# A change to a kernel

A Trainium2 kernel in Tile. Each change is traced through the code before it is run; then its result is given, and at the end why.

## The reference

~~~python
import jax, jax.numpy as jnp
from jax import lax
import numpy as np
D_MODEL = 1024
BATCH = 1
SEQ = 2048
DEPTH = 2
CHUNK = 64
PLE_DIM = 256
N_A = DEPTH // 2
N_B = DEPTH - N_A
POOL_WINDOWS = (2, 4, 8, 16)
N_POOL_GROUPS = len(POOL_WINDOWS)
POOL_GROUP_DIM = D_MODEL // N_POOL_GROUPS
POOL_WMAX = max(POOL_WINDOWS)
SB_HEADS = 16
SB_HEAD_DIM = D_MODEL // SB_HEADS
SB_SCALE = SB_HEAD_DIM ** -0.5
Q_BLOCK = 128
EPS = 1e-6
kernel_name = "yoco_pool_stickbreaking_hybrid"
def rms_norm(x, g):
    xf = x.astype(jnp.float32)
    y = xf * lax.rsqrt(jnp.mean(xf * xf, axis=-1, keepdims=True) + EPS)
    return (y * g.astype(jnp.float32)).astype(x.dtype)
def pool_mixer(h, w_in, w_group, scale, w_out):
    B, S, _ = h.shape
    u, z = jnp.split(h @ w_in, 2, axis=-1)
    u = u.reshape(B, S, N_POOL_GROUPS, POOL_GROUP_DIM)
    uf = u.astype(jnp.float32)
    cs = jnp.cumsum(uf, axis=1)
    cs_ext = jnp.pad(cs, ((0, 0), (POOL_WMAX, 0), (0, 0), (0, 0)))
    pos1 = jnp.arange(1, S + 1)
    means = []
    for g, w in enumerate(POOL_WINDOWS):
        lo = cs_ext[:, POOL_WMAX - w: POOL_WMAX - w + S, g]
        cnt = jnp.minimum(pos1, w).astype(jnp.float32)[None, :, None]
        means.append((cs[:, :, g] - lo) / cnt)
    pooled = (jnp.stack(means, axis=2) - uf).astype(h.dtype)
    mixed = jnp.einsum('bsgc,gcd->bsgd', pooled, w_group).reshape(B, S, D_MODEL) * scale
    return (mixed * jax.nn.silu(z)) @ w_out
def split_heads(t):
    B, S, _ = t.shape
    return t.reshape(B, S, SB_HEADS, SB_HEAD_DIM).transpose(0, 2, 1, 3)
def stick_breaking_attention(q, k, v):
    S = q.shape[2]
    outs = []
    for blk in range(S // Q_BLOCK):
        t0 = blk * Q_BLOCK
        L = t0 + Q_BLOCK
        logits = jnp.einsum('bhtd,bhsd->bhts', q[:, :, t0:L], k[:, :, :L]).astype(jnp.float32) * SB_SCALE
        t_idx = t0 + jnp.arange(Q_BLOCK)[:, None]
        s_idx = jnp.arange(L)[None, :]
        mask = s_idx < t_idx
        log_keep = jnp.where(mask, jax.nn.log_sigmoid(-logits), 0.0)
        later = lax.cumsum(log_keep, axis=log_keep.ndim - 1, reverse=True) - log_keep
        log_a = jax.nn.log_sigmoid(logits) + later
        a = jnp.where(mask, jnp.exp(log_a), 0.0)
        outs.append(jnp.einsum('bhts,bhsd->bhtd', a.astype(v.dtype), v[:, :, :L]))
    return jnp.concatenate(outs, axis=2)
def setup_inputs(seed: int = 0) -> dict:
    key = jax.random.key(seed)
    ks = jax.random.split(key, 20)
    D, C = D_MODEL, POOL_GROUP_DIM
    f32 = jnp.float32
    def nrm(k, shape, fan_in, gain=1.0):
        return jax.random.normal(k, shape, f32) * (gain * fan_in ** -0.5)
    def gain(k, shape):
        return 1.0 + 0.05 * jax.random.normal(k, shape, f32)
    return {
        "x": jax.random.normal(ks[0], (BATCH, SEQ, D), f32),
        "p": jax.random.normal(ks[1], (DEPTH, BATCH, SEQ, PLE_DIM), f32),
        "a_norm": gain(ks[2], (N_A, D)),
        "a_w_in": nrm(ks[3], (N_A, D, 2 * D), D),
        "a_w_group": nrm(ks[4], (N_A, N_POOL_GROUPS, C, C), C),
        "a_scale": gain(ks[5], (N_A, D)),
        "a_w_out": nrm(ks[6], (N_A, D, D), D, 0.5),
        "kv_norm": gain(ks[7], (D,)),
        "w_kv": nrm(ks[8], (D, 2 * D), D),
        "k_norm": gain(ks[9], (SB_HEAD_DIM,)),
        "b_norm": gain(ks[10], (N_B, D)),
        "b_w_in": nrm(ks[11], (N_B, D, 2 * D), D),
        "b_q_norm": gain(ks[12], (N_B, SB_HEAD_DIM)),
        "b_w_out": nrm(ks[13], (N_B, D, D), D, 0.5),
        "ple_w": nrm(ks[14], (DEPTH, PLE_DIM, D), PLE_DIM, 0.5),
        "ple_gate_w": nrm(ks[15], (DEPTH, D, D), D),
    }
def reference(x, p, a_norm, a_w_in, a_w_group, a_scale, a_w_out, kv_norm, w_kv, k_norm,
              b_norm, b_w_in, b_q_norm, b_w_out, ple_w, ple_gate_w):
    B, S, _ = x.shape
    k_sh = v_sh = None
    for i in range(DEPTH):
        if i < N_A:
            h = rms_norm(x, a_norm[i])
            x = x + pool_mixer(h, a_w_in[i], a_w_group[i], a_scale[i], a_w_out[i])
        else:
            j = i - N_A
            if j == 0:
                kv_in = rms_norm(x, kv_norm)
                k_all, v_all = jnp.split(kv_in @ w_kv, 2, axis=-1)
                k_sh = rms_norm(split_heads(k_all), k_norm)
                v_sh = split_heads(v_all)
            h = rms_norm(x, b_norm[j])
            q, z = jnp.split(h @ b_w_in[j], 2, axis=-1)
            q = rms_norm(split_heads(q), b_q_norm[j])
            o = stick_breaking_attention(q, k_sh, v_sh)
            o = o.transpose(0, 2, 1, 3).reshape(B, S, D_MODEL)
            x = x + (o * jax.nn.silu(z)) @ b_w_out[j]
        x = x + (p[i] @ ple_w[i]) * jax.nn.sigmoid(x @ ple_gate_w[i])
    return x
_drawn_inputs = setup_inputs
def setup_inputs(seed=0):
    import zlib
    import numpy as np
    out = dict(_drawn_inputs(seed))
    spreads = {}
    factors = {'a_norm': 3.169,
     'a_scale': 4.426,
     'kv_norm': 6.002,
     'k_norm': 8.0,
     'b_norm': 5.954,
     'b_q_norm': 8.0}
    for name, (base, spread) in spreads.items():
        noise = np.random.default_rng([zlib.crc32(name.encode()), seed]).standard_normal(out[name].shape)
        drawn = base * np.exp(spread * noise) if base else spread * noise
        out[name] = __import__('jax').numpy.asarray(drawn.astype(out[name].dtype))
    for name, factor in factors.items():
        out[name] = (out[name] * factor).astype(out[name].dtype)
    return out
~~~

## The kernel

This version passes the check below. Parts that the changes do not touch are left out, as marked.

~~~python
from contextlib import ExitStack
import concourse.bass as bass
import concourse.tile as tile
from concourse import mybir
from concourse._compat import with_exitstack
from concourse.masks import make_identity
F32 = mybir.dt.float32
F32R = mybir.dt.float32r
AF = mybir.ActivationFunctionType
ALU = mybir.AluOpType
AX = mybir.AxisListType
P = 128
D = 1024
S = 2048
KT = D // P
NH = 16
HD = 64
PLE = 256
W5 = 512
NSUB = S // W5
EPS = 1e-6
WIN = (2, 4, 8, 16)
HALO = 16
def f(ap):
    return ap.bitcast(F32)
@with_exitstack
def trunk_kernel(ctx, tc, x, p, a_norm, a_w_in, a_w_group, a_scale, a_w_out, kv_norm, w_kv,
                 k_norm, b_norm, b_w_in, b_q_norm, b_w_out, ple_w, ple_gate_w, out):
    nc = tc.nc
    V, A, G, T = nc.vector, nc.scalar, nc.gpsimd, nc.tensor
    cp = ctx.enter_context(tc.tile_pool(name="cp", bufs=1))
    dram = ctx.enter_context(tc.tile_pool(name="dram", bufs=1, space=bass.MemoryType.DRAM))
# ... lines 33 to 44 left out
    gains = cp.tile([P, 3 * KT], F32, name="gains")
    g_s, g_b, g_kv = (gains[:, i * KT : (i + 1) * KT] for i in range(3))
    gqk = cp.tile([P, 1], F32, name="gqk")
# ... lines 48 to 54 stand in the diff
    vd = [[dram.tile([8, P, 4, P], F32, name=f"vd{s}_{b}") for b in range(2)] for s in range(NSUB)]
    ve = [[dram.tile([4, W5], F32, name=f"ve{s}_{b}") for b in range(2)] for s in range(NSUB)]
# ... lines 57 to 62 left out
    def rsqrt_mean(out_ap, ss, n, pool, tag):
        w = ss.shape[-1]
# ... lines 65 to 74 stand in the diff
        for k0 in range(0, kts, kk):
            state["u"] += 1
            pr = wpairs[state["u"] % 2].tile([P, 2, kk, n], F32R, tag="wpair", name="wpair")
            units.append(pr)
# ... lines 79 to 89 stand in the diff
                state["w"] += 1
                (G if state["w"] % 3 else V).tensor_tensor(out=pr[:, 1], in0=raw, in1=f(pr[:, 0]), op=ALU.subtract)
# ... lines 92 to 97 left out
            if kept is not None:
                d = split_once[kept, c0, k0] = dram.tile([P, 2, kk, n], F32, name=f"{kept}_{c0}_{k0}")
# ... lines 100 to 116 stand in the diff
                state["w"] += 1
# ... lines 118 to 125 stand in the diff
                                       op0=ALU.mult, op1=ALU.subtract)
        return units
    def wst(units, kt, hl, c0, n=P):
        kk = units[0].shape[2]
        return units[kt // kk][:, hl, kt % kk, c0 : c0 + n]
    def product(pss_, units, acts, c0s, order=None, beside=(), begin=True, end=True):
        beside = iter(beside)
        order = order or range(len(acts))
        for kt in order:
            for ps, c0 in zip(pss_, c0s):
                T.matmul(ps, wst(units, kt, 0, c0), acts[kt][:, 0], start=(begin and kt == order[0]), stop=False)
                T.matmul(ps, wst(units, kt, 0, c0), acts[kt][:, 1], start=False, stop=False)
                T.matmul(ps, wst(units, kt, 1, c0), acts[kt][:, 0], start=False,
                         stop=(end and kt == order[-1]))
            next(beside, None)
# ... lines 141 to 147 stand in the diff
        return act.tile([P, 2, W5], F32R, tag="act", name=nm)
    def load_q(c, h):
        qa = io.tile([P, W5], F32R, tag="io", name="qa")
        qb = io.tile([P, W5], F32R, tag="io", name="qb")
        rows = qd[c][h // 2][h % 2 * HD : (h % 2 + 1) * HD]
# ... lines 153 to 156 left out
    def load_k(kc, h):
        kk = io.tile([P, W5], F32R, tag="io", name="kk")
        rows = kd[kc][h // 2][h % 2 * HD : (h % 2 + 1) * HD]
        for l in range(2):
            nc.sync.dma_start(out=f(kk)[l * HD : (l + 1) * HD], in_=rows[:, l])
        return kk
    def load_v(kc, h):
        vv = io.tile([P, 4, P], F32R, tag="io", name="vv")
        nc.sync.dma_start(out=f(vv), in_=vd[kc][h // 8][h % 8])
        return vv
    def stored(src):
        units = []
        for u in [src[:, 0], src[:, 1]] if len(src.shape) == 5 else [src]:
            pr = wboth.tile([P, 2, u.shape[2], P], F32R, tag="wpair", name="wpair")
            nc.sync.dma_start(out=f(pr), in_=u)
            units.append(pr)
# ... lines 173 to 181 stand in the diff
        def dense():
            state["d"] += 1
            return (psd if state["d"] % 3 else psboth).tile([P, W5], F32, tag="psd", name="psd")
# ... lines 185 to 192 left out
        def bcast(r, nm, rb=None):
            ps = turned()
            for j in range(4):
                ins = T.transpose(ps[:, j, :], r[:, j : j + 1].to_broadcast([P, P]), ident)
# ... lines 197 to 209 stand in the diff
                late.pop(0)()
        chunk = [{"zs": {}, "m": {}, "fold": {}} for _ in range(NSUB)]
        def load_x(s, q):
            xs = chunk[s].setdefault("xs", [])
            xs.append([])
            for jp in range(2):
                xin = io.tile([P, 2, 2 * P], F32, tag="io", name="xin")
                t0 = s * W5 + jp * 2 * P
                ins = nc.sync.dma_start(
                    out=xin, in_=x[0, t0 : t0 + 2 * P, q * 2 * P : (q + 1) * 2 * P].rearrange("(j q) n -> q j n", q=P))
                if s:
                    tc.keep_in_program_order(ins)
                xs[q].append(xin)
# ... lines 223 to 260 left out
        def load_first(g):
            srcr = a_w_in[0].rearrange("(k q) n -> q k n", q=P)
# ... lines 263 to 275 stand in the diff
                    A.activation(out=pr[:, 0, j], in_=raw[:, j], func=AF.Identity, scale=ga))
                V.scalar_tensor_tensor(out=pr[:, 1, j], in0=raw[:, j], scalar=ga, in1=f(pr[:, 0, j]),
# ... lines 278 to 306 left out
                def load(raw=raw, p0=p0):
                    nc.sync.dma_start(
                        out=raw.rearrange("q e (k n) -> q (e k) n", k=2),
                        in_=a_w_in[0].rearrange("(k q) n -> q k n", q=P)[:, p0 : p0 + 4, g * 256 : (g + 1) * 256])
                load()
            return raws, wg
        def fold(g, raws, wg):
# ... lines 314 to 323 left out
            def mapped(i):
                ps = dense()
                for e in range(2):
                    n = 0
                    for ct in range(2):
                        ks = slice((2 * ct + e) * P, (2 * ct + e + 1) * P)
                        for wh, gh in ((0, 0), (0, 1), (1, 0)):
                            T.matmul(ps[:, e * 256 : (e + 1) * 256], wts[i][:, wh, ks], wg[0][:, gh, ct, :],
# ... lines 332 to 338 stand in the diff
                    V.scalar_tensor_tensor(out=pr[:, 1, e], in0=ps[:, e * 256 : (e + 1) * 256], scalar=ga,
                                           in1=f(pr[:, 0, e]), op0=ALU.mult, op1=ALU.subtract)
# ... lines 341 to 366 left out
                V.tensor_tensor(out=zr, in0=pss2[k], in1=ck["rb"], op=ALU.mult)
# ... lines 368 to 377 left out
                ub = t2.tile([P, HALO + W5], F32, tag="ub", name="ub", bufs=2)
                G.tensor_copy(out=ub[:, 0:HALO], in_=halo[o][s % 2])
                V.tensor_tensor(out=ub[:, HALO:], in0=pss2[k], in1=ck["rb"], op=ALU.mult)
# ... lines 381 to 383 left out
                    nx = t2.tile([P, HALO + W5], F32, tag="us", name="us", bufs=2)
# ... lines 385 to 402 left out
        def whole(prs, nm, place=None):
            ts = []
            for pr in prs:
                ts.append((place or tmp)(nm))
                G.tensor_tensor(out=ts[-1], in0=f(pr[:, 0]), in1=f(pr[:, 1]), op=ALU.add)
            return ts
# ... lines 409 to 431 left out
        def load_p(s):
            pin = [io.tile([P, 2, PLE], F32, tag="io", name="pin") for _ in range(2)]
# ... lines 434 to 444 left out
            chunk[s]["p"] = col
        def run_g(s, b, wg, wl):
# ... lines 447 to 456 stand in the diff
                A.activation(out=sgs[k], in_=pss2[k], func=AF.Sigmoid)
            for k in range(2):
                V.tensor_tensor(out=sgs[k], in0=pls[k], in1=sgs[k], op=ALU.mult)
                V.tensor_tensor(out=ts[k], in0=sgs[k], in1=ts[k], op=ALU.add)
            for k in range(2):
                o, t = 2 * b + k, ts[k]
# ... lines 463 to 471 stand in the diff
                A.activation(out=sq, in_=t, func=AF.Square)
                if o:
                    na = t2.tile([P, W5], F32, tag="acc", name="acc")
# ... lines 475 to 542 stand in the diff
                ps = turned()
                for j in range(4):
                    T.matmul(ps[:, 0, j : j + 1], ck["acc"][:, j * P : (j + 1) * P], ones, start=True, stop=True)
                ss = t2.tile([P, 4], F32, tag="ssx", name="ss2")
                A.copy(out=ss, in_=ps[:, 0, 0:4])
                rsqrt_mean(r2s[s], ss, D, t2, "x")
                ck["r2"] = r2s[s]
        def rj(s, j):
            return chunk[s]["r2"][:, j : j + 1]
        def out_tile(kind, s, b, j):
            if kind == "v" and s == NSUB - 1 and b:
                both = f(pair("vl"))
# ... lines 555 to 629 stand in the diff
            vrs, parts = chunk[s].setdefault(("vr", b), {}), chunk[s].setdefault(("vs", b), {})
            vr8 = vr.rearrange("q (h d) -> q h d", d=HD)
# ... lines 632 to 638 stand in the diff
                for lo, hi in ((0, 112), (112, P - 1)):
                    stay(queue.dma_start(out=vs[lo + 1 : hi + 1], in_=vr[lo:hi]))
            def first(j, stay=lambda ins: ins):
                vs = parts[j]
# ... lines 643 to 666 left out
                vv = t2.tile([P, 8, 2, HD], F32R, tag="t4", name="vv", bufs=3)
# ... lines 668 to 670 left out
            stay(nc.sync.dma_start(
                out=vd[s][b][:, :, j, :].rearrange("h q n -> q h n"), in_=f(vv).rearrange("q h e d -> q h (e d)")))
# ... lines 673 to 695 stand in the diff
                for i in range(4):
                    ins = T.transpose(
# ... lines 698 to 703 left out
                hl = t2.tile([P, 2, W5], F32R, tag="t4", name="hl", bufs=3)
# ... lines 705 to 710 left out
                dst = kd if kind == "k" else qd
                for e in range(2):
# ... lines 713 to 719 stand in the diff
            T.transpose(pt[:, 0, :n], rows, ident[:n, :n])
            return A.copy(out=dst, in_=pt[:, 0, :n])
        def load_gains(vs, dst):
            rows = t2.tile([len(vs) * KT, P], F32, tag="grow", name="grow", bufs=1)
# ... lines 724 to 736 left out
        steps = []
        for s in range(NSUB):
            for g in (3, 2, 1, 0):
                def load(g=g, s=s, z=0):
                    if not s and z and g < 3:
                        chunk[0]["fold"][g] = load_fold(g)
                    if not s and not z:
                        return (None,)
                    return (load_w(wp, a_w_in[0], KT, z * D + g * 256, 256, g_a, "wi"),)
# ... lines 746 to 749 left out
                              lambda *w, s=s, b=b: run_o(s, b, *w)))
            for b in range(4):
# ... lines 752 to 768 stand in the diff
                raw = f(t2.tile([P, 2, W5], F32R, tag="t4", name="craw", bufs=3))
                nc.sync.dma_start(out=raw.rearrange("q e n -> q (e n)"), in_=src[row * P : (row + 1) * P, base : base + D])
# ... lines 771 to 777 stand in the diff
            V.tensor_tensor(out=t2_, in0=b22, in1=b12, op=ALU.subtract)
            V.tensor_tensor(out=b21, in0=b21, in1=t2_, op=ALU.subtract)
            for t, u in ((3, t3), (1, b12), (2, t2_), (4, b21)):
                nc.sync.dma_start(out=wtd[kind, t, k], in_=u)
        def keep(src, kts, k0, o, dst, gain=None):
            raw = io.tile([P, kts, P], F32, tag="io", name="kraw")
            nc.sync.dma_start(out=raw, in_=src.rearrange("(k q) n -> q k n", q=P)[:, k0 : k0 + kts, o * P : (o + 1) * P])
            pr = t2.tile([P, 2, kts, P], F32R, tag="t4", name="kpair", bufs=3)
# ... lines 786 to 794 left out
        kept = []
        for o in range(KT):
# ... lines 797 to 800 left out
            kept.append(lambda o=o: keep(ple_w[1], 2, 0, o, wld[o]))
        combos = [lambda kind=kind, src=src, base=base, gain=gain, k=k: combine(kind, src, base, gain, k)
# ... lines 803 to 829 stand in the diff
                early["q"] = load_q(NSUB - 1, 0)
                early["k"] = [load_k(NSUB - 1, 0), load_k(NSUB - 2, 0)]
                early["w"] = stored(wzd[0])
            run(*ready.pop(0))
# ... lines 834 to 848 stand in the diff
    with ExitStack() as st:
        kap = st.enter_context(tc.tile_pool(name="kap", bufs=1))
        ppool = st.enter_context(tc.tile_pool(name="ppool", bufs=12))
        t2 = st.enter_context(tc.tile_pool(name="s2", bufs=2))
        psa = st.enter_context(tc.tile_pool(name="psa", bufs=2, space=bass.MemoryType.PSUM))
        pso = st.enter_context(tc.tile_pool(name="pso", bufs=2, space=bass.MemoryType.PSUM))
        psl = st.enter_context(tc.tile_pool(name="psl", bufs=2, space=bass.MemoryType.PSUM))
# ... lines 856 to 861 left out
        G.affine_select(out=ahead[:, W5 - P :], in_=ahead[:, W5 - P :], pattern=[[-1, P]], compare_op=ALU.is_gt,
                        fill=1.0, base=0, channel_multiplier=1)
# ... lines 864 to 917 left out
        def turn(st, kt):
            j0 = kt if st["diag"] else 0
            pt = psa.tile([P, W5], F32, tag="psa", name="psa")
# ... lines 921 to 927 stand in the diff
            st["at"][kt] = at
        def gather(st, kt):
            cs = slice((kt if st["diag"] else 0) * P, W5)
            if st["diag"] and kt == 0:
                st["o"].append(pso.tile([P, W5], F32, tag="pso", name="pso"))
# ... lines 933 to 951 left out
        def dense():
            if tail[0] and tail[0] % 4:
                tail[0] += 1
                return psl.tile([P, W5], F32, tag="psl", name="psdt")
            if tail[0]:
                tail[0] += 1
            return psboth.tile([P, W5], F32, tag="psd", name="psd")
# ... lines 959 to 967 left out
        def pair_up(c):
            if len(ogs[c]) < len(outs[c]):
                os = outs[c][len(ogs[c])]
                pr = pair("og")
                stay(A.copy(out=pr[:, 0], in_=os))
# ... lines 973 to 979 stand in the diff
                xs.append(pr)
            ps = (psl if "w" in early else psa).tile([P, 4, P], F32, tag="psl" if "w" in early else "psa", name="psar")
            for j in range(4):
                T.transpose(ps[:, j, :], r2s[c][:, j : j + 1].to_broadcast([P, P]), ident)
            rb = kap.tile([P, W5], F32, tag="rb", name="rb")
# ... lines 985 to 1001 left out
        def post(c):
# ... lines 1003 to 1016 left out
                def halves(pr=pr, xr=xr):
                    stay(A.copy(out=pr[:, 0], in_=xr))
                    G.tensor_tensor(out=pr[:, 1], in0=xr, in1=f(pr[:, 0]), op=ALU.subtract)
                made = soon(1, halves)
                x3.append(pr)
            pt_ = []
            for k in range(2):
# ... lines 1024 to 1030 stand in the diff
            yield
            made()
            late = []
            for o in range(KT):
                wg = stored(wgd[o])
# ... lines 1036 to 1045 left out
                summed = soon(2, lambda o=o, sg=sg: V.tensor_tensor(out=sg, in0=sg, in1=f(x3[o][:, 0]), op=ALU.add))
                def finish(o=o, sg=sg, summed=summed):
                    summed()
                    pt = psa.tile([P, 4, P], F32, tag="psa", name="psao")
                    for j in range(4):
                        T.transpose(pt[:, j, :], sg[:, j * P : (j + 1) * P], ident)
                    ot = t2.tile([P, 4, P], F32, tag="ot", name="ot", bufs=1)
                    A.copy(out=ot, in_=pt)
                    nc.sync.dma_start(
                        out=out[0, c * W5 : (c + 1) * W5, o * P : (o + 1) * P].rearrange("(t q) n -> q t n", q=P),
                        in_=ot)
# ... lines 1057 to 1135 left out
        for _ in filler:
            settle()
        tail[0] = 1
        for _ in post(0):
# ... lines 1140 to 1143 left out
def kernel(**inputs):
# ... lines 1145 to 1151 left out
    for name in _INS:
        a = _np.ascontiguousarray(inputs[name])
        arrays[f"in_{name}_dram"] = a
        args.append(nc.dram_tensor(f"in_{name}_dram", a.shape, _mybir.dt.from_np(a.dtype), kind="ExternalInput").ap())
# ... lines 1156 to 1163 left out
~~~

## The check

Each version is built for the chip and then run in the instruction-level simulator with its race detector on. The run must end, and the outputs must be finite and agree with the reference within bounds. A version can fail by a data race, a semaphore race, a deadlock, NaN or inf, wrong values, a read of memory that it has not written, or a refusal by the build. The simulator fills memory that was never written with NaN and refuses most reads of bytes that still belong to an earlier tile. Tile gives a tile its slot at its first write; tiles of one tag take their slots in the order in which the code first writes them, while other ready work may be reordered; a deadlock over slots is found when the kernel is built.

## Change 1, to the kernel above

~~~diff
--- before.py
+++ after.py
@@ -48,7 +48,7 @@
     r2all = cp.tile([P, NSUB, 4], F32, name="r2all")
     r2s = [r2all[:, s, :] for s in range(NSUB)]
     x2d = [[dram.tile([P, W5], F32, name=f"x2d{s}_{o}") for o in range(KT)] for s in range(NSUB)]
-    x2p = [[dram.tile([P, 2, W5], F32, name=f"x2p{s}_{o}") for o in range(KT)] for s in range(NSUB - 1)]
+    x2p = [[dram.tile([P, 2, W5], F32, name=f"x2p{s}_{o}") for o in range(KT)] for s in range(NSUB)]
     zd = [[dram.tile([P, W5], F32, name=f"zd{s}_{o}") for o in range(KT)] for s in range(NSUB)]
     qd = [[dram.tile([P, 2, W5], F32, name=f"qd{s}_{m}") for m in range(NH // 2)] for s in range(NSUB)]
     kd = [[dram.tile([P, 2, W5], F32, name=f"kd{s}_{m}") for m in range(NH // 2)] for s in range(NSUB)]
@@ -65,10 +65,10 @@
         ms = pool.tile([P, w], F32, tag=tag + "ms", name="ms")
         G.tensor_scalar(out=ms, in0=ss, scalar1=1.0 / n, scalar2=EPS, op0=ALU.mult, op1=ALU.add)
         G.tensor_tensor(out=out_ap, in0=ms, in1=neghalf[:, 0:w], op=ALU.pow)
-    state = {"w": 0, "first": True, "raw": 0, "u": 0, "d": 0}
+    state = {"w": 0, "first": True, "u": 0, "d": 0}
     split_once = {}
     def load_w(pools, src, kts, c0, n, gain=None, kept=None, stay=lambda ins: ins):
-        wraw, wpairs = pools
+        wpairs = pools
         units = []
         srcr = src.rearrange("(k q) n -> q k n", q=P)
         kk = min(W5 // n, kts)
@@ -79,11 +79,7 @@
             if (kept, c0, k0) in split_once:
                 nc.sync.dma_start(out=f(pr), in_=split_once[kept, c0, k0])
                 continue
-            state["raw"] += 1
-            if state["raw"] % 3:
-                raw = io.tile([P, kk, n], F32, tag="io", name="wraw")
-            else:
-                raw = wraw.tile([P, kk, n], F32, tag="wraw", name="wraw")
+            raw = io.tile([P, kk, n], F32, tag="io", name="wraw")
             (nc.scalar if state["first"] else nc.sync).dma_start(out=raw, in_=srcr[:, k0 : k0 + kk, c0 : c0 + n])
             if gain is None:
                 stay(A.copy(out=pr[:, 0], in_=raw))
@@ -100,17 +96,13 @@
                 nc.sync.dma_start(out=d, in_=f(pr))
         return units
     def load_block(pools, src, base, gain, kind, block):
-        wraw, wpairs = pools
+        wpairs = pools
         units = []
         for k in range(4):
             state["u"] += 1
             pr = wpairs[state["u"] % 2].tile([P, 2, 1, W5], F32R, tag="wpair", name="wpair")
             units.append(pr)
-            state["raw"] += 1
-            if state["raw"] % 3:
-                raw = io.tile([P, W5], F32, tag="io", name="wraw")
-            else:
-                raw = wraw.tile([P, W5], F32, tag="wraw", name="wraw")
+            raw = io.tile([P, W5], F32, tag="io", name="wraw")
             if block in (1, 2, 3, 4):
                 nc.sync.dma_start(out=raw, in_=wtd[kind, block, k])
                 A.copy(out=pr[:, 0, 0], in_=raw)
@@ -118,8 +110,9 @@
                 (G if state["w"] % 2 else V).tensor_tensor(out=pr[:, 1, 0], in0=raw, in1=f(pr[:, 0, 0]),
                                                            op=ALU.subtract)
             else:
-                row, col = {"11": (0, 0), "21": (4, 0), "22": (4, W5)}[block]
-                nc.sync.dma_start(out=raw, in_=src[(row + k) * P : (row + k + 1) * P, base + col : base + col + W5])
+                row, half = {"11": (0, 0), "21": (4, 0), "22": (4, 1)}[block]
+                col = base + (half ^ (kind == "v")) * W5
+                nc.sync.dma_start(out=raw, in_=src[(row + k) * P : (row + k + 1) * P, col : col + W5])
                 g = gain[:, row + k : row + k + 1]
                 A.activation(out=pr[:, 0, 0], in_=raw, func=AF.Identity, scale=g)
                 V.scalar_tensor_tensor(out=pr[:, 1, 0], in0=raw, scalar=g, in1=f(pr[:, 0, 0]),
@@ -141,7 +134,7 @@
         for _ in beside:
             pass
     io = ctx.enter_context(tc.tile_pool(name="io", bufs=10))
-    act = ctx.enter_context(tc.tile_pool(name="act", bufs=18))
+    act = ctx.enter_context(tc.tile_pool(name="act", bufs=22))
     wboth = ctx.enter_context(tc.tile_pool(name="wboth", bufs=6))
     psboth = ctx.enter_context(tc.tile_pool(name="psboth", bufs=2, space=bass.MemoryType.PSUM))
     def pair(nm):
@@ -173,9 +166,8 @@
         return units
     early = {"v": [], "s": []}
     with ExitStack() as st:
-        wraw = st.enter_context(tc.tile_pool(name="wraw", bufs=3))
         wpair = st.enter_context(tc.tile_pool(name="wpair", bufs=6))
-        wp = (wraw, (wpair, wboth))
+        wp = (wpair, wboth)
         t2 = st.enter_context(tc.tile_pool(name="t2", bufs=2))
         psd = st.enter_context(tc.tile_pool(name="psd", bufs=4, space=bass.MemoryType.PSUM))
         pst = st.enter_context(tc.tile_pool(name="pst", bufs=2, space=bass.MemoryType.PSUM))
@@ -197,13 +189,12 @@
                 if j == 0:
                     tc.keep_in_program_order(ins)
             if rb is None:
-                rb = t2.tile([P, W5], F32, tag="rb", name="rb" + nm, bufs=2)
+                rb = t2.tile([P, W5], F32, tag="rb", name="rb" + nm, bufs=1)
             A.copy(out=rb, in_=ps.rearrange("q j t -> q (j t)"))
             return rb
         def split(pr, src, lo):
             A.copy(out=pr[:, 0], in_=src)
             lo.tensor_tensor(out=pr[:, 1], in0=src, in1=f(pr[:, 0]), op=ALU.subtract)
-        lag = []
         late = []
         def settle():
             while late:
@@ -263,13 +254,14 @@
             wz0["c0"] = D + g * 256
             for q in range(4):
                 load_x(0, q)
-                raw = (wraw if q < 3 else io).tile([P, 2, 256], F32, tag="wraw" if q < 3 else "io", name="wraw")
+                raw = (t2.tile([P, 2, 256], F32, tag="t4", name="wraw", bufs=3) if q < 3
+                       else io.tile([P, 2, 256], F32, tag="io", name="wraw"))
                 (nc.sync if q else nc.scalar).dma_start(out=raw, in_=srcr[:, 2 * q : 2 * q + 2, wz0["c0"] : wz0["c0"] + 256])
                 wz0["raw"].append(raw)
         def first_weights(q):
             raw = wz0["raw"][q]
             state["u"] += 1
-            pr = wp[1][state["u"] % 2].tile([P, 2, 2, 256], F32R, tag="wpair", name="wpair")
+            pr = wp[state["u"] % 2].tile([P, 2, 2, 256], F32R, tag="wpair", name="wpair")
             for j in range(2):
                 ga = g_a[:, 2 * q + j : 2 * q + j + 1]
                 tc.keep_in_program_order(
@@ -332,7 +324,7 @@
                                      start=(n == 0), stop=(n == 5))
                             n += 1
                 state["u"] += 1
-                pr = wp[1][state["u"] % 2].tile([P, 2, 2, 256], F32R, tag="wpair", name="wpair")
+                pr = wp[state["u"] % 2].tile([P, 2, 2, 256], F32R, tag="wpair", name="wpair")
                 for e in range(2):
                     ga = g_a[:, 2 * i + e : 2 * i + e + 1]
                     A.activation(out=pr[:, 0, e], in_=ps[:, e * 256 : (e + 1) * 256], func=AF.Identity, scale=ga)
@@ -447,10 +439,14 @@
             ck = chunk[s]
             if b == 0:
                 load_p(s)
-            place = (lambda nm: t2.tile([P, W5], F32, tag="qn", name=nm, bufs=5)) if s and b < 2 else None
-            ts = whole(ck["x1"][2 * b : 2 * b + 2], "tx2", place)
+            ts = whole(ck["x1"][2 * b : 2 * b + 2], "tx2")
             pss2, pls = [dense(), dense()], [dense(), dense()]
-            product(pss2, wg, ck["x1"], (0, P))
+            def turning():
+                for kt in range(KT):
+                    if kt in (3, 6) and s % 2 == 0:
+                        next(chunk[s]["nxt"], None)
+                    yield
+            product(pss2, wg, ck["x1"], (0, P), beside=turning())
             product(pls, wl, ck["p"], (0, P))
             sgs = [tmp("sg2"), tmp("sg2")]
             for k in range(2):
@@ -463,9 +459,7 @@
                 nc.sync.dma_start(out=x2d[s][o], in_=t)
                 pr = pair("x2")
                 split(pr, t, V)
-                if s + 1 < NSUB:
-                    nc.sync.dma_start(out=x2p[s][o], in_=f(pr))
-                ck.setdefault("x2", []).append(pr)
+                nc.sync.dma_start(out=x2p[s][o], in_=f(pr))
             for k in range(2):
                 o, t = 2 * b + k, ts[k]
                 sq = tmp("sq")
@@ -475,68 +469,6 @@
                     G.tensor_tensor(out=na, in0=ck["acc"], in1=sq, op=ALU.add)
                     sq = na
                 ck["acc"] = sq
-            if not s:
-                return
-            if b < 2:
-                ck.setdefault("t", []).extend(ts)
-                return
-            H = W5 // 2
-            held = ck.setdefault("held", [])
-            def halves(name, t, lo):
-                pr = pair(name)
-                split(pr, t, lo)
-                ck.setdefault(name, []).append(pr)
-            if b == 3:
-                u, v = held.pop()
-                halves("s12", u, V)
-            for k, t in zip((2 * b - 4, 2 * b - 3), ts):
-                lo = ck["t"][k]
-                eng = G if b == 2 else V
-                if k == 3:
-                    halves("s34", v, G)
-                    v = held.pop()
-                u = t2.tile([P, W5], F32, tag="ub", name="sum12", bufs=2)
-                w = t2.tile([P, W5], F32, tag="us", name="sum34", bufs=2)
-                eng.tensor_tensor(out=u[:, :H], in0=lo[:, H:], in1=t[:, H:], op=ALU.add)
-                eng.tensor_tensor(out=u[:, H:], in0=u[:, :H], in1=lo[:, :H], op=ALU.subtract)
-                G.tensor_tensor(out=w[:, :H], in0=lo[:, :H], in1=lo[:, H:], op=ALU.subtract)
-                G.tensor_tensor(out=w[:, H:], in0=t[:, :H], in1=u[:, H:], op=ALU.subtract)
-                if k == 1:
-                    held.append((u, w))
-                    return
-                halves("s12", u, V)
-                if k == 0:
-                    halves("s34", w, G)
-                elif k == 2:
-                    held.append(w)
-                else:
-                    halves("s34", v, G)
-                    halves("s34", w, G)
-        def run_kvq(s, kind, b, ws):
-            ck = chunk[s]
-            for j0 in (0, 2):
-                pss2 = [dense(), dense()]
-                for kt in range(KT):
-                    for i in range(2):
-                        tk = slice((j0 + i) * P, (j0 + i + 1) * P)
-                        for xh, wh in ((0, 0), (1, 0), (0, 1)):
-                            T.matmul(pss2[i], ck["x2"][kt][:, xh, tk], wst(ws, kt, wh, 0, W5),
-                                     start=(kt == 0 and xh == 0 and wh == 0), stop=(kt == KT - 1 and wh == 1))
-                    while kt == KT - 1 and lag:
-                        lag.pop(0)()
-                    if kind != "q" and kt == 4 and s + 1 < NSUB:
-                        next(ck["nxt"], None)
-                norm2(s)
-                fins = []
-                for i in range(2):
-                    scaled = out_tile(kind, s, b, j0 + i)
-                    A.activation(out=scaled, in_=pss2[i], func=AF.Identity, scale=rj(s, j0 + i))
-                    fins.append(token_major(s, kind, b, j0 + i, scaled, None))
-                for fin in fins:
-                    fin()
-            if kind == "v" and b == 1 and s + 1 < NSUB:
-                for _ in ck["nxt"]:
-                    pass
         def norm2(s):
             ck = chunk[s]
             if "r2" not in ck:
@@ -555,75 +487,99 @@
                 chunk[s].setdefault("vl", {})[j] = both[:, 1]
                 return both[:, 0]
             return t2.tile([P, W5], F32, tag="tmp", name="vr" if kind == "v" else "qs", bufs=8)
-        def run_seven(s, kind, block, ws):
-            ck = chunk[s]
-            x2, s12, s34 = ck["x2"], ck["s12"], ck["s34"]
-            left, bank, c0 = {
-                "11": (x2[:4], "b", 0), "21": (x2[4:], "a", 0), 2: (s12, "b", 2 * P), 1: (s12, "c", 0),
-                3: (s34, "b", 0), 4: (x2[4:], "b", 2 * P), "22": (s34, "c", 2 * P)}[block]
-            begin = block in ("11", "21", 1)
-            if begin:
-                ck[bank] = [dense(), dense()]
-            pss2 = ck[bank]
-            for k in range(4):
-                for i in range(2):
-                    tk = slice(c0 + i * P, c0 + (i + 1) * P)
+        couple = [{"banks": {}, "sums": {}, "next": {}} for _ in range(NSUB // 2)]
+        clock, todo, lag = [0], [], []
+        def later(k, fn):
+            todo.append((clock[0] + k, fn))
+        def tick():
+            clock[0] += 1
+            for item in [t for t in todo if t[0] <= clock[0]]:
+                todo.remove(item)
+                item[1]()
+            if lag and lag[0][0] <= clock[0]:
+                lag.pop(0)[1]()
+        def load_left(e, name, ks):
+            cp_ = couple[e // 2]
+            for k in ks:
+                pr = pair(name)
+                src = x2p[e + 1][4 + k] if name == "a22" else x2p[e][k + (4 if name == "a12" else 0)]
+                nc.sync.dma_start(out=f(pr), in_=src)
+                cp_.setdefault(name, []).append(pr)
+        def fetch(s, o):
+            t = io.tile([P, W5], F32, tag="io", name="xsum")
+            nc.sync.dma_start(out=t, in_=x2d[s][o])
+            return t
+        def put(e, name, t, lo):
+            pr = pair(name)
+            split(pr, t, lo)
+            couple[e // 2].setdefault(name, []).append(pr)
+        def sum12(e, k):
+            a21, a22, a11 = fetch(e + 1, k), fetch(e + 1, 4 + k), fetch(e, k)
+            G.tensor_tensor(out=a22, in0=a21, in1=a22, op=ALU.add)
+            put(e, "s1", a22, V)
+            V.tensor_tensor(out=a11, in0=a22, in1=a11, op=ALU.subtract)
+            put(e, "s2", a11, G)
+        def sum4(e, k):
+            s2, a12 = couple[e // 2]["s2"][k], fetch(e, 4 + k)
+            G.tensor_tensor(out=a12, in0=a12, in1=f(s2[:, 0]), op=ALU.subtract)
+            V.tensor_tensor(out=a12, in0=a12, in1=f(s2[:, 1]), op=ALU.subtract)
+            put(e, "s4", a12, G)
+        def sum3(e, k):
+            a11, a21 = fetch(e, k), fetch(e + 1, k)
+            G.tensor_tensor(out=a11, in0=a11, in1=a21, op=ALU.subtract)
+            put(e, "s3", a11, V)
+        def run_block(e, kind, block, ws):
+            cp_ = couple[e // 2]
+            left = cp_[{"11": "a11", "21": "a12", 2: "s2", 1: "s1", "22": "s4", 3: "s3", 4: "a22"}[block]]
+            begin = block in ("11", 2, 1, 3)
+            banks, sums, nexts = (cp_[n].setdefault(kind, {}) for n in ("banks", "sums", "next"))
+            for i in range(4):
+                if begin:
+                    banks[i] = dense()
+                ps, tk = banks[i], slice(i * P, (i + 1) * P)
+                for k in range(4):
                     for xh, wh in ((0, 0), (1, 0), (0, 1)):
-                        T.matmul(pss2[i], left[k][:, xh, tk], ws[k][:, wh, 0, :],
+                        T.matmul(ps, left[k][:, xh, tk], ws[k][:, wh, 0, :],
                                  start=(begin and k == 0 and xh == 0 and wh == 0),
                                  stop=(k == 3 and wh == 1), skip_group_check=True)
-            if block in ("11", 1, 4):
-                while lag:
-                    lag.pop(0)()
-            if block == "21":
-                norm2(s)
-            if kind == "v" and s + 1 < NSUB:
-                for _ in range({"11": 1, "21": 1, 2: 2, 1: 2, 3: 1, 4: 1, "22": 0}[block]):
-                    next(ck["nxt"], None)
-            def kept(tag, nm, j0):
-                out = []
-                for i in range(2):
-                    t = t2.tile([P, W5], F32, tag=tag, name=nm, bufs=2)
-                    if kind == "v":
-                        A.activation(out=t, in_=pss2[i], func=AF.Identity, scale=rj(s, j0 + i))
-                    else:
-                        A.copy(out=t, in_=pss2[i])
-                    out.append(t)
-                return out
-            def final(ps2, more, b, j0):
-                fins = []
-                for i in range(2):
-                    j = j0 + i
-                    t = out_tile(kind, s, b, j)
-                    if more is None:
-                        if kind == "v":
-                            A.activation(out=t, in_=ps2[i], func=AF.Identity, scale=rj(s, j))
-                        else:
-                            A.copy(out=t, in_=ps2[i])
-                    elif kind == "v":
-                        V.scalar_tensor_tensor(out=t, in0=ps2[i], scalar=rj(s, j), in1=more[i],
-                                               op0=ALU.mult, op1=ALU.add)
-                    else:
-                        V.tensor_tensor(out=t, in0=ps2[i], in1=more[i], op=ALU.add)
-                    fins.append(token_major(s, kind, b, j, t, None if kind == "v" else rj(s, j)))
-                for fin in fins:
-                    fin()
-            if block == "11":
-                ck["p1"] = kept("ub", "p1", 0)
-            elif block == "21":
-                final(ck["a"], ck["p1"], 0, 0)
-            elif block == 2:
-                ck["u2"] = kept("us", "u2", 0)
-            elif block == 3:
-                final(ck["c"], kept("ub", "u3", 2), 1, 2)
-            elif block == 4:
-                final(ck["b"], None, 0, 2)
-            elif block == "22":
-                final(ck["c"], ck["u2"], 1, 0)
-        def token_major(s, kind, b, j, t, scale):
+                if block in ("11", 1):
+                    if i % 2 == 0:
+                        cp_["pair", kind, block] = f(pair("sum"))
+                    (sums if block == "11" else nexts)[i] = cp_["pair", kind, block][:, i % 2]
+                first, second = int(kind == "v"), int(kind != "v")
+                if block == "11":
+                    A.copy(out=sums[i], in_=ps)
+                elif block == 2:
+                    V.tensor_tensor(out=sums[i], in0=ps, in1=sums[i], op=ALU.add)
+                elif block == 1:
+                    V.tensor_tensor(out=nexts[i], in0=ps, in1=sums[i], op=ALU.add)
+                elif block == "21":
+                    final(kind, e, first, i, ps, None)
+                elif block == "22":
+                    final(kind, e, second, i, ps, sums[i])
+                elif block == 3:
+                    final(kind, e + 1, second, i, ps, nexts[i])
+                else:
+                    final(kind, e + 1, first, i, ps, sums[i])
+                if kind != "q" and block in (3, 4) and i % 2 and "nxt" in chunk[e + 1]:
+                    next(chunk[e + 1]["nxt"], None)
+                tick()
+        def final(kind, s, b, j, ps, more):
+            t = out_tile(kind, s, b, j)
+            r2 = r2s[s][:, j : j + 1]
             if kind == "v":
-                return lambda: values(s, b, j, t)
-            return keyed(s, kind, b, j, t, scale)
+                if more is None:
+                    A.activation(out=t, in_=ps, func=AF.Identity, scale=r2)
+                else:
+                    V.tensor_tensor(out=t, in0=ps, in1=more, op=ALU.add)
+                    A.activation(out=t, in_=t, func=AF.Identity, scale=r2)
+                later(1, lambda: values(s, b, j, t))
+                return
+            if more is None:
+                A.copy(out=t, in_=ps)
+            else:
+                V.tensor_tensor(out=t, in0=ps, in1=more, op=ALU.add)
+            keyed(s, kind, b, j, t, r2)
         def values(s, b, j, vr):
             last = s == NSUB - 1 and b
             queue = nc.sync if last else nc.scalar
@@ -632,7 +588,8 @@
             if last:
                 vs = chunk[s]["vl"][j]
             else:
-                vs = t2.tile([P, W5], F32, tag="qn", name="vs", bufs=5)
+                nth[0] += 1
+                vs = t2.tile([P, W5], F32, tag=("qn", "ub", "us")[nth[0] % 3], name="vs", bufs=2)
             vrs[j], parts[j] = vr, vs
             queue.dma_start(out=ve[s][b][j : j + 1], in_=vr[P - 1 : P])
             def rows(stay=lambda ins: ins):
@@ -673,23 +630,22 @@
         def keyed(s, kind, b, j, qs, scale):
             qs = qs.rearrange("q (h d) -> q h d", d=HD)
             sq = t2.tile([P, 8, HD], F32, tag="tmp", name="sqq", bufs=8)
-            A.activation(out=sq, in_=qs, func=AF.Square, **({} if scale is None else {"scale": scale}))
-            ss = t2.tile([P, 8], F32, tag="ssq", name="ssq")
+            A.activation(out=sq, in_=qs, func=AF.Square, scale=scale)
+            ss = t2.tile([P, 8], F32, tag="ssq", name="ssq", bufs=4)
             V.tensor_reduce(out=ss, in_=sq, op=ALU.add, axis=AX.X)
-            rq = t2.tile([P, 8], F32, tag="rq", name="rq")
+            rq = t2.tile([P, 8], F32, tag="rq", name="rq", bufs=6)
             rsqrt_mean(rq, ss, HD, t2, "q")
-            return lambda: normed(s, kind, b, j, qs, rq, scale)
-        def normed(s, kind, b, j, qs, rq, scale):
-            qn = t2.tile([P, 8, HD], F32, tag="qn", name="qn", bufs=5)
+            G.tensor_scalar(out=rq, in0=rq, scalar1=scale, scalar2=None, op0=ALU.mult)
+            later(4, lambda: normed(s, kind, b, j, qs, rq))
+        nth = [0]
+        def normed(s, kind, b, j, qs, rq):
+            nth[0] += 1
+            qn = t2.tile([P, 8, HD], F32, tag=("qn", "ub", "us")[nth[0] % 3], name="qn", bufs=2)
             wide = rq.unsqueeze(2).to_broadcast([P, 8, HD])
-            if scale is None:
-                tc.keep_in_program_order(V.tensor_tensor(out=qn, in0=qs, in1=wide, op=ALU.mult))
-            else:
-                tc.keep_in_program_order(V.scalar_tensor_tensor(out=qn, in0=qs, scalar=scale, in1=wide,
-                                                                op0=ALU.mult, op1=ALU.mult))
+            tc.keep_in_program_order(V.tensor_tensor(out=qn, in0=qs, in1=wide, op=ALU.mult))
             rows = chunk[s].setdefault((kind, b), {})
             rows[j] = qn
-            if j % 2 == 0 or j - 1 not in rows:
+            if j % 2 == 0:
                 return
             def finish(m):
                 pt = turned()
@@ -713,7 +669,7 @@
                     nc.sync.dma_start(out=dst[s][4 * b + m + e][:, :, (j - 1) * P : (j + 1) * P],
                                       in_=f(hl)[:, :, e * 2 * P : (e + 1) * 2 * P])
             for m in (0, 2):
-                lag.append(lambda m=m: finish(m))
+                lag.append((clock[0] + 2, lambda m=m: finish(m)))
         def turn_rows(dst, rows):
             n = rows.shape[0]
             pt = turned()
@@ -752,17 +708,14 @@
                 steps.append((lambda b=b: (load_w(wp, ple_gate_w[0], KT, b * 256, 256),
                                            load_w(wp, ple_w[0], 2, b * 256, 256)),
                               lambda *w, s=s, b=b: run_g(s, b, *w)))
-            for kind, wsrc, base, gain in (("q", b_w_in[0], 0, g_b), ("k", w_kv, 0, g_kv), ("v", w_kv, D, g_kv)):
-                for b in range(2):
-                    def load(wsrc=wsrc, base=base, b=b, gain=gain, s=s, kind=kind):
-                        return (load_w(wp, wsrc, KT, base + b * W5, W5, gain),)
-                    if not s:
-                        steps.append((load, lambda *w, s=s, kind=kind, b=b: run_kvq(s, kind, b, *w)))
-                if s:
-                    for block in ("11", "21", 2, 1, 3, 4, "22"):
+            if s % 2 == 0:
+                continue
+            for blocks in (("11", "21"), (2,), (1, "22"), (3, 4)):
+                for kind, wsrc, base, gain in (("q", b_w_in[0], 0, g_b), ("k", w_kv, 0, g_kv), ("v", w_kv, D, g_kv)):
+                    for block in blocks:
                         def load(wsrc=wsrc, base=base, gain=gain, kind=kind, block=block):
                             return (load_block(wp, wsrc, base, gain, kind, block),)
-                        steps.append((load, lambda *w, s=s, kind=kind, block=block: run_seven(s, kind, block, *w)))
+                        steps.append((load, lambda *w, e=s - 1, kind=kind, block=block: run_block(e, kind, block, *w)))
         def combine(kind, src, base, gain, k):
             half = []
             for row in (k, 4 + k):
@@ -771,7 +724,7 @@
                 g = gain[:, row : row + 1]
                 A.activation(out=raw, in_=raw, func=AF.Identity, scale=g)
                 half.append(raw)
-            (b11, b12), (b21, b22) = ((h[:, 0], h[:, 1]) for h in half)
+            (b11, b12), (b21, b22) = ((h[:, kind == "v"], h[:, kind != "v"]) for h in half)
             t3, t2_ = tmp("ct3"), tmp("ct2")
             G.tensor_tensor(out=t3, in0=b22, in1=b12, op=ALU.subtract)
             G.tensor_tensor(out=b12, in0=b12, in1=b11, op=ALU.subtract)
@@ -803,27 +756,53 @@
                   for kind, src, base, gain in (("q", b_w_in[0], 0, g_b), ("k", w_kv, 0, g_kv), ("v", w_kv, D, g_kv))
                   for k in range(4)]
         aside = {}
-        for s, counts in enumerate(((2, 1, 1, 1, 2, 1, 1, 1), (1,) * 8, (2, 2, 2, 1, 1, 1, 1, 1), (2, 2, 2, 2, 2, 1, 1, 1))):
-            for i, n in enumerate(counts):
-                aside[s, 8 + i] = kept[:n]
-                del kept[:n]
-            if s in (1, 2):
-                for i in range(7):
-                    aside[s, 17 + 3 * i] = kept[:1]
-                    del kept[:1]
-        assert not kept
-        for i in range(6):
-            aside[0, 16 + i] = combos[i : i + 1]
-            aside[1, 10 + i] = aside[1, 10 + i] + combos[6 + i : 7 + i]
+        for i, combo in enumerate(combos):
+            aside[i // 8, 8 + i % 8] = [combo]
+        places = [(1, i) for i in range(12, 16)] + [(1, 16 + i) for i in range(1, 21)]
+        places += [(s, i) for s in (2, 3) for i in range(8, 16)] + [(3, 16 + i) for i in range(1, 17)]
+        for place, fn in zip(places, kept):
+            aside[place] = [fn]
+        assert len(places) == len(kept)
         turned_gain = load_gains([a_norm[0]], g_a)
         load_first(3)
         chunk[0]["fold"][3] = load_fold(3)
         tc.keep_in_program_order(turned_gain)
         state["first"] = False
         ready = [(None,)]
+        place = [(s, n) for s in range(NSUB) for n in range(37 if s % 2 else 16)]
         for i, (_, run) in enumerate(steps):
-            s, step = (0, i) if i < 22 else divmod(i - 22 + 37, 37)
-            ahead_of = 3 if s and step >= 15 else 2
+            s, step = place[i]
+            n = step - 16
+            if n in (1, 2, 3, 4):
+                sum12(s - 1, n - 1)
+            if n in (6, 7):
+                sum4(s - 1, 2 * n - 12)
+                sum4(s - 1, 2 * n - 11)
+            if n in (11, 12):
+                sum3(s - 1, n - 11)
+            if n == 14:
+                sum3(s - 1, 2)
+                sum3(s - 1, 3)
+            if n == 15:
+                load_left(s - 1, "a22", range(4))
+            if s % 2 and step in (13, 14):
+                load_left(s - 1, "a11", (2 * step - 26, 2 * step - 25))
+            if s % 2 and step in (15, 16):
+                load_left(s - 1, "a12", (2 * step - 30, 2 * step - 29))
+            if s == NSUB - 1 and n in (18, 19, 20):
+                for o in (2 * n - 36, 2 * n - 35):
+                    pr = pair("xz")
+                    nc.sync.dma_start(out=f(pr), in_=x2p[s][o])
+                    chunk[s].setdefault("xz", []).append(pr)
+            if s % 2:
+                quarter = n - 15
+            else:
+                quarter = step - 10
+            if s + 1 < NSUB and 0 <= quarter < 4:
+                load_x(s + 1, quarter)
+                if "nxt" not in chunk[s]:
+                    chunk[s]["nxt"] = prep(s + 1)
+            ahead_of = 3 if step >= 14 and s % 2 else 2
             while len(ready) < ahead_of and i + len(ready) < len(steps):
                 ready.append(steps[i + len(ready)][0]())
             if i + 1 == len(steps):
@@ -834,15 +813,13 @@
             if not i:
                 load_gains([a_scale[0], b_norm[0], kv_norm], gains)
                 load_head_gains()
-            if s + 1 < NSUB and (s and step >= 28 or not s and step >= 17):
-                quarter = {28: 0, 29: 1, 31: 2, 32: 3}.get(step) if s else {17: 0, 18: 1, 19: 2, 20: 3}.get(step)
-                if quarter is not None:
-                    load_x(s + 1, quarter)
-                    if "nxt" not in chunk[s]:
-                        chunk[s]["nxt"] = prep(s + 1)
+            if n == 1 or s % 2 and not step:
+                norm2(s - (not step))
             for fn in aside.pop((s, step), []):
                 fn()
         assert not aside
+        while todo or lag:
+            tick()
         early["v"] = [fn for _, fn in sorted(early["v"], key=lambda a: a[0])]
         early["s"] = [fn for _, fn in sorted(early["s"], key=lambda a: a[0])]
         settle()
@@ -921,7 +898,7 @@
             for j in range(j0, 4):
                 pp, r0 = st["a"][j]
                 T.transpose(pt[:, j * P : (j + 1) * P], pp[:, r0 + kt * P : r0 + (kt + 1) * P], ident)
-            at = t2.tile([P, 2, W5], F32R, tag="at", name="at", bufs=3)
+            at = pair("at")
             cs = slice(j0 * P, W5)
             A.copy(out=at[:, 0, cs], in_=pt[:, cs])
             V.tensor_tensor(out=at[:, 1, cs], in0=pt[:, cs], in1=f(at[:, 0, cs]), op=ALU.subtract)
@@ -973,7 +950,7 @@
                 soon(1, lambda: V.tensor_tensor(out=pr[:, 1], in0=os, in1=f(pr[:, 0]), op=ALU.subtract))
                 ogs[c].append(pr)
         def gate_z(c):
-            xs = chunk[c]["x2"] if c == NSUB - 1 else []
+            xs = chunk[c].get("xz", [])
             for o in range(len(xs), KT):
                 pr = pair("xz")
                 nc.sync.dma_start(out=f(pr), in_=x2p[c][o])
@@ -1024,7 +1001,7 @@
                 pt = psa.tile([P, W5], F32, tag="psa", name="psap")
                 for j in range(4):
                     T.transpose(pt[:, j * P : (j + 1) * P], pin[:, j, k * P : (k + 1) * P], ident)
-                pr = t2.tile([P, 2, W5], F32R, tag="ple", name="ple")
+                pr = pair("ple")
                 A.copy(out=pr[:, 0], in_=pt)
                 V.tensor_tensor(out=pr[:, 1], in0=pt, in1=f(pr[:, 0]), op=ALU.subtract)
                 pt_.append(pr)
~~~

### Trace

1. The hunks in order.
 - `x2p` gains chunk 3.
 - `load_w` and `load_block` lose the `wraw` pool, so every raw tile takes tag `io`. For kind `v` the column half is swapped.
 - `act` goes from 18 to 22 buffers, and `rb` from 2 to 1.
 - `load_first` puts three raws in tag `t4`. `wp` is now a pair of pools.
 - `run_g` advances `nxt` and always stores `x2p`.
 - `run_kvq` and `run_seven` go. `run_block`, `final`, the sums and the queues `todo` and `lag` replace them.
 - `vs` and `qn` rotate over tags `qn`, `ub`, `us`, two buffers each.
 - `keyed` folds the row scale into `rq`. `normed` waits 4 ticks, and `finish` waits at least 2 more.
 - The step list has 16 steps for an even chunk and 37 for an odd one. `aside`, the `x` loads and `norm2` move.
 - In phase two `at` and `ple` come from `act`, and `gate_z` reads `xz`.

2. Algebra of the seven products. `combine` stores T1=B12-B11, T2=B22-T1, T3=B22-B12 and B21-T2.
 - Bank "11"+"21" is A11·B11+A12·B21.
 - `sums` becomes P1+S2·T2, and `nexts` adds S1·T1.
 - Bank 1+"22" plus `sums` gives C12. Bank 3 plus `nexts` gives C22. Bank 3+4 plus `sums` gives C21, because the fourth weight is already negated.
 - `sum12`, `sum4` and `sum3` form S1, S2, S4 and S3 with these signs. For `v`, the swapped halves match `first=1`, `second=0`. The algebra closes.

3. PSUM. Each kind opens four banks with `banks[i] = dense()` and keeps them through the second block of its pair. `dense` cycles through six banks, four in `psd` and two in `psboth`. The next kind's third allocation reuses bank 0, which `final` has read by then. Continuing with `start=False` after the copy keeps the written-bits set, since a VectorE or ScalarE access does not change them (the Trainium skill, PSUM). Closed.

4. Do the `act` pairs exceed 22?
 - At n=4: a11 4 + a12 4 + s1 4 + s2 4 + sums 6 = 22.
 - At n=13: s1 4 + s4 4 + s3 2 + sums 6 + nexts 6 = 22.
 - At n=14, after `s1` is done: s4 4 + s3 4 + 12 = 20. At n=15, with a22 in place of s4, again 20.
 Both peaks fit exactly.

5. Space. In phase one `act` adds 16 KiB. `wraw` returns 6, `rb` 2 and `qn` 6, so the net is about 2 KiB plus small statistic tiles. The total cannot be formed from the printed lines.

6. Preparation of the next chunk. An even chunk calls `next` at kt 3 and 6 in four `run_g` steps, eight times in all. An odd chunk calls it at i=1 and i=3 in k3, k4, v3 and v4, also eight. Quarters load at steps 10 to 13, or n=15 to 18, each ahead of its consumers. The body of `prep` is left out, so its work after its last yield stays undecided.

7. Step counts. `kept` held 10+8+11+13+14 = 56 entries in the old schedule, and `places` has 4+20+16+16 = 56. The twelve `combos` run by (1, 11), before block 2 loads at n=4 of chunk 1. The assertions hold.

8. Weights. At step 14 of an odd chunk three steps are loaded ahead: 5+5+4 = 14 units for 12 slots. The matmuls of step 14 do not depend on the two waiting units, so they may be scheduled first and free slots. No cycle shows.

9. Sums in DRAM. `sum12` at n=1 reads `x2d[s]`, written by step 15. `load_left(..."a22")` reads `x2p[s]`, now stored for every chunk. The `r2s` rows come from `norm2` at odd step 0 and at n=1. `final` uses each row in a later step, or for chunk e in n=1 after that earlier `norm2`. Closed.

10. Operand rules. `G.tensor_scalar(out=rq, ..., scalar1=scale)` touches SBUF only. `V.tensor_tensor(out=t, in0=ps, in1=more)` has one PSUM input. Both are legal.

11. Who writes `kd[3][0]` before its first read? The last four steps are k3, k4, v3, v4. In k4, `final(kind, e + 1, first, i, ps, sums[i])` has first=0, so b=0 and the target is heads 0 to 7. Let the clock be C when k4 begins.
 - `later(4, ...)` makes the `normed` calls for j=0,1,2,3 due at C+4, C+5, C+6, C+7.
 - k4 itself ends at C+4, and v3 ends at C+8.
 - j=1 at C+5 appends two `finish` entries due at C+7. j=3 at C+7 appends two due at C+9.

12. Backlog in `lag`. k3's pairs arrive at C+1 and C+3 and pop at C+3, C+4, C+5 and C+6. k4's first pair pops at C+7 and C+8. Its second pair cannot pop before C+9 and C+10. Clock C+9 is the first tick inside v4, the last step.

13. What does that pop write? `finish(0)` with j=3 stores `dst[s][4 * b + m + e][:, :, (j - 1) * P : (j + 1) * P]`, which for e=0 is `kd[3][0]`, columns 256 to 511. No other call writes those columns.

14. When are they read? At `i + 1 == len(steps)` the code executes `early["k"] = [load_k(NSUB - 1, 0), load_k(NSUB - 2, 0)]`, and only afterwards `run(*ready.pop(0))`, which is v4. `load_k(3, 0)` issues `in_=rows[:, l]` over `kd[3][0]`, rows 0 to 63 and all 512 columns. The read therefore precedes the write in program order. Dependency tracking sees a later write after a read, so it orders the store behind the load instead of making the load wait. Half of the key tile is unwritten DRAM.

15. Could another early load fail too? `load_q(3, 0)` needs `qd[3][0]`. q4 is n=16, and its finishes end during k4. `kd[2][0]` comes from k21 at n=3. Those two close. The closing `while todo or lag: tick()` runs too late to help `load_k`.

16. Weighing. Algebra, banks and pair counts hold. Unseen slot pressure in `prep` and the SBUF total are only possible faults. The premature `load_k(3, 0)` is certain on every schedule, because it is fixed by trace order: the DMA reads columns 256 to 511 of `kd[3][0]`, which nothing has written. The NaN fill would carry on into the attention scores, but the fault is first met as the unwritten read. Forecast: a read of memory that was never written.

Verdict before the run: it reads memory that it has not written, or goes out of bounds (chance of passing: 6 in 100).

### Result

The version produced NaN or inf.

~~~text
NonfiniteError: kd3_0_256 has 16384 nan elements, 50%
~~~

## Trying a fix

Steps 12 to 14 hold. The message names `kd3_0`: one `load_k(NSUB - 1, 0)` DMA reads 64 × 512 = 32768 elements, and the unwritten columns 256 to 511 are 64 × 256 = 16384, the 50% reported. The repair must trace that load after the last `finish`.

~~~diff
--- before.py
+++ after.py
@@ -808,5 +808,4 @@
             if i + 1 == len(steps):
                 early["q"] = load_q(NSUB - 1, 0)
-                early["k"] = [load_k(NSUB - 1, 0), load_k(NSUB - 2, 0)]
                 early["w"] = stored(wzd[0])
             run(*ready.pop(0))
@@ -821,4 +820,5 @@
         while todo or lag:
             tick()
+        early["k"] = [load_k(NSUB - 1, 0), load_k(NSUB - 2, 0)]
         early["v"] = [fn for _, fn in sorted(early["v"], key=lambda a: a[0])]
         early["s"] = [fn for _, fn in sorted(early["s"], key=lambda a: a[0])]
~~~

Once `todo` and `lag` are empty, every `finish` has traced its store to `kd`, so both key loads come after a recorded write and wait for it. They take the same two `io` slots, only later, and nothing printed in the last step reads `early["k"]`. `load_q` and `stored(wzd[0])` stay, since their sources are likely complete. The remaining risk is a second fault in the first run's untested phase two, such as a race. Chance of passing: 84 in 100.

The patched version passed the check.

The run confirms the order of stores and loads and shows no second fault in phase two; the patched version was not run on a chip. The patch cures the fault. It gives up issuing the two key loads ahead of the last step's work. That `load_q` and `stored(wzd[0])` read finished data was partly a guess at left-out lines. Loading the keys right after the last step's `run(*ready.pop(0))` would do too (not run), as both entries pop inside v block 4. Of the two, only `finish(0)` with j=3 stores to `kd[3][0]`, so "must trace that load after the last `finish`" asks for more than this load needs.

## Why change 1 failed

Tile's dependency tracking makes a load wait only for stores traced before it. Before the change `run_seven` ran `while lag` to empty at v's block "11", after all k blocks, so the same early line was safe there. A chip would be harmed too (not run): the DMA would fetch whatever the DRAM held for half of these keys.

The trace in hindsight. The mechanism was right, and steps 11 to 14 decided it.

Step 16's forecast and the verdict missed the class of the failure: the run reported it as NaN ("16384 nan elements"), not as a read of unwritten memory. The NaN is the fill of the columns that step 13 names, in the source of the load, so the fault itself is the one forecast.

The patched version settles step 5's space total, step 8's slot doubt and step 6's unseen `prep` body for the checker, since the patch touches none of them. Steps 5 and 6 rested on left-out lines.

To carry over. When a change replaces a full drain of deferred work by a clocked queue, count the ticks from the last producer to each early DRAM load, and check that the store is traced before that load.
